# A change to a kernel

A Trainium2 kernel in Tile. Each change is traced through the code before it is run; then its result is given, and at the end why.

## The inputs

From the reference program:

~~~python
D_MODEL = 2048
BATCH = 1
SEQ = 512
DEPTH = 1
CHUNK = 64
N_META = 16
HEAD_DIM = 128
SB_HEADS = 8
FOX_HEADS = 8
SB_WIDTH = SB_HEADS * HEAD_DIM
FOX_WIDTH = FOX_HEADS * HEAD_DIM
MIX_WIDTH = SB_WIDTH + FOX_WIDTH
C_IN = 3 * SB_WIDTH + 4 * FOX_WIDTH + FOX_HEADS
Q_BLOCK = 128
PEER_HEADS = 8
PEER_TOPK = 16
N_KEYS = 128
N_EXPERTS = N_KEYS * N_KEYS
D_KEY = 256
PEER_BLOCK = 128
EPS = 1e-6
kernel_name = "hymba_sbfox_peer_block"
_drawn_inputs = setup_inputs
def setup_inputs(seed: int = 0) -> dict:
    key = jax.random.key(seed)
    ks = jax.random.split(key, 15)
    f32 = jnp.float32
    nrm = lambda k, shape, s: jax.random.normal(k, shape, f32) * s
    gain = lambda k, shape: 1.0 + 0.02 * jax.random.normal(k, shape, f32)
    return {
        "x": nrm(ks[0], (BATCH, SEQ, D_MODEL), 1.0),
        "meta_tokens": nrm(ks[1], (N_META, D_MODEL), 1.0),
        "norm_mix": gain(ks[2], (DEPTH, D_MODEL)),
        "w_in": nrm(ks[3], (DEPTH, D_MODEL, C_IN), D_MODEL ** -0.5),
        "b_forget": jax.random.uniform(ks[4], (DEPTH, FOX_HEADS), f32, 1.0, 4.0),
        "fox_q_gain": gain(ks[5], (DEPTH, HEAD_DIM)),
        "fox_k_gain": gain(ks[6], (DEPTH, HEAD_DIM)),
        "sb_out_gain": gain(ks[7], (DEPTH, SB_WIDTH)),
        "fox_out_gain": gain(ks[8], (DEPTH, FOX_WIDTH)),
        "w_out": nrm(ks[9], (DEPTH, MIX_WIDTH, D_MODEL), MIX_WIDTH ** -0.5),
        "norm_ffn": gain(ks[10], (DEPTH, D_MODEL)),
        "peer_w_query": nrm(ks[11], (DEPTH, D_MODEL, PEER_HEADS * D_KEY), D_MODEL ** -0.5),
        "peer_sub_keys": nrm(ks[12], (DEPTH, PEER_HEADS, 2, N_KEYS, D_KEY // 2), (D_KEY // 2) ** -0.5),
        "peer_u": nrm(ks[13], (DEPTH, N_EXPERTS, D_MODEL), D_MODEL ** -0.5),
        "peer_v": nrm(ks[14], (DEPTH, N_EXPERTS, D_MODEL), PEER_HEADS ** -0.5),
    }
def setup_inputs(seed=0):
    import zlib
    import numpy as np
    out = dict(_drawn_inputs(seed))
    spreads = {}
    factors = {'fox_q_gain': 4.804,
     'fox_k_gain': 4.974,
     'sb_out_gain': 8.268,
     'fox_out_gain': 15.421,
     'norm_ffn': 8.418}
    for name, (base, spread) in spreads.items():
        noise = np.random.default_rng([zlib.crc32(name.encode()), seed]).standard_normal(out[name].shape)
        drawn = base * np.exp(spread * noise) if base else spread * noise
        out[name] = __import__('jax').numpy.asarray(drawn.astype(out[name].dtype))
    for name, factor in factors.items():
        out[name] = (out[name] * factor).astype(out[name].dtype)
    return out
~~~

## The kernel

This version passes the check below. Parts that the changes do not touch are left out, as marked.

~~~python
import math
from contextlib import ExitStack
import concourse.bass as bass
import concourse.tile as tile
from concourse import mybir
from concourse.masks import make_identity
from concourse._compat import with_exitstack
F32 = mybir.dt.float32
F32R = mybir.dt.float32r
F16 = mybir.dt.float16
BF16 = mybir.dt.bfloat16
I32 = mybir.dt.int32
U32 = mybir.dt.uint32
AF = mybir.ActivationFunctionType
OP = mybir.AluOpType
AX = mybir.AxisListType
PSUM = bass.MemoryType.PSUM
DRAM = bass.MemoryType.DRAM
P = 128
T = 512
NM = 16
S = T + NM
D = 2048
KD = D // P
NH = 8
NTB = T // P
TOPK = 16
PH = 8
TD0 = 128
TD = T - TD0
# ... lines 31 to 40 stand in the diff
    def __init__(self):
        self.q = {}
    def add(self, lane, gen, wait, m=False):
        self.q.setdefault(lane, []).append([gen, wait, m])
    def busy(self, lane):
        return bool(self.q.get(lane))
    def _step(self, lane):
        t = self.q[lane][0]
        try:
            t[1], t[2] = next(t[0])
        except StopIteration:
            self.q[lane].pop(0)
            return True
        return False
    def piece(self):
        m_used = False
        for lane in list(self.q):
            if not self.q[lane]:
                continue
            if self.q[lane][0][1] > 0:
                self.q[lane][0][1] -= 1
            while self.q[lane]:
                t = self.q[lane][0]
                if t[1] > 0 or (t[2] and m_used):
                    break
                m_used = m_used or t[2]
                self._step(lane)
    def drain(self):
        while any(self.q.values()):
            for lane in list(self.q):
                if self.q[lane]:
                    self._step(lane)
@with_exitstack
def hymba_peer(ctx: ExitStack, tc: tile.TileContext, xT, w_in, w_fl, b_fg, g_mix, g_q, g_k, g_merge,
               w_out, g_ffn, w_q, keysT, uT, u, v, out, dbg=None):
    nc = tc.nc
    dbg = dbg or {}
    def pool(name, bufs=1, **kw):
        return tc.tile_pool(name=name, bufs=bufs, **kw)
    cst = ctx.enter_context(pool("cst"))
    wp = ctx.enter_context(pool("wp", 3))
    bigx = ExitStack()
    big = bigx.enter_context(pool("big", 16))
    scr = ctx.enter_context(pool("scr", 1, space=DRAM))
    psZ = ctx.enter_context(pool("psZ", 2, space=PSUM))
    g_scr = scr.tile([NGB, P, P, GB], F32, name="g_scr")
    a_scr = scr.tile([NPRE, P, TD], F32, name="a_scr")
    h_scr = scr.tile([T, D], F32, name="h_scr")
    nc.scalar.preload_act_table_set("natural_log_exp_and_others")
    ident = cst.tile([P, P], F32, name="ident")
# ... lines 91 to 97 left out
    ones = cst.tile([P, P], F32, name="ones")
# ... lines 99 to 133 left out
    gmix = cst.tile([P, KD], F32, name="gmix")
# ... lines 135 to 142 left out
    scale = 1.0 / math.sqrt(P)
    nc.vector.tensor_scalar(gqs, gq, scale, None, op0=OP.mult)
    gk = cst.tile([P, 1], F32, name="gk")
    nc.sync.dma_start(gk, g_k)
    bfg = cst.tile([NH, 1], F32, name="bfg")
    nc.sync.dma_start(bfg, b_fg)
    def rsqrt(pl, ss, n, shape, tag):
        def tl(n):
            if callable(pl):
                return pl(shape, F32, n + tag)
            return pl.tile(shape, F32, name=n + tag, tag=n, bufs=1)
        va = tl("rs_v")
        nc.scalar.activation(va, ss, AF.Identity, bias=eps[:shape[0]], scale=1.0 / n)
        y = tl("rs_y")
        t = tl("rs_t")
        nc.scalar.activation(t, va, AF.Ln)
        nc.scalar.activation(y, t, AF.Exp, scale=-0.5)
        nc.vector.tensor_tensor(t, y, y, op=OP.mult)
        nc.vector.scalar_tensor_tensor(t, va, -0.5, t, op0=OP.mult, op1=OP.mult)
        nc.vector.scalar_tensor_tensor(y, t, 1.5, y, op0=OP.add, op1=OP.mult)
        return y
    def split(hi, lo, src, lo_eng=None):
        nc.scalar.copy(hi, src)
        (lo_eng or nc.vector).tensor_tensor(lo, src, hi.bitcast(F32), op=OP.subtract)
    lanes = Lanes()
    PE = {mybir.EngineType.PE}
    psfx = ExitStack()
    mnx = ExitStack()
    mnx.enter_context(tc.manual_schedule(engines=PE))
    psF = psfx.enter_context(pool("psF", 1, space=PSUM))
    def pj(name):
        return psF.tile([P, 512], F32, name=name, tag="pj", bufs=4)
    def pmisc(name):
        return psF.tile([P, 512], F32, name=name, tag="m", bufs=1)
# ... lines 177 to 183 stand in the diff
                wl = wp.tile([P, 4, P], F32R, name=f"wl_{nm}_{hf}{qd}", tag="wl", bufs=3)
                split(wh, wl, wr[:, qd * 4:qd * 4 + 4, :], lo_eng)
                for kk in range(4):
                    k = hf * 8 + qd * 4 + kk
                    for n, (wt, ht) in enumerate(((wh, hh), (wh, hl), (wl, hh))):
                        for i, (lo, hi) in enumerate(ranges):
                            nc.tensor.matmul(ps[i][:, :hi - lo], wt[:, kk, :], ht[k][:, lo:hi],
                                             start=(k == 0 and n == 0), stop=(k == KD - 1 and n == 2))
                lanes.piece()
        return ps
# ... lines 194 to 229 stand in the diff
        with ExitStack() as actx:
            at = actx.enter_context(pool("at", 2))
# ... lines 232 to 251 stand in the diff
            nc.scalar.activation(fa_, fa_, AF.Ln, bias=1.0)
            nc.vector.scalar_tensor_tensor(fa_, fb_, 0.0, fa_, op0=OP.min, op1=OP.subtract)
            nc.vector.memset(fb_, 1.0)
            fc_ = raw.tile([NH, S], F32, name="fc", tag="raw")
            nc.vector.tensor_tensor_scan(fc_, fb_, fa_, 0.0, op0=OP.mult, op1=OP.add)
            fch = qk.tile([NH, S], F32R, name="fch")
            fcl = qk.tile([NH, S], F32R, name="fcl")
            split(fch, fcl, fc_)
            ssg = [raw.tile([P, T], F32, name=f"ssg{i}", tag="ssm", bufs=2) for i in range(2)]
            def qk_tiles(h):
                r = {}
                for nm, w in (("q", T), ("k", S)):
                    r[nm + "h"] = at.tile([P, w], F32R, name=f"{nm}h{h}", tag=nm + "h")
                    r[nm + "l"] = at.tile([P, w], F32R, name=f"{nm}l{h}", tag=nm + "l")
                return r
# ... lines 267 to 273 stand in the diff
                        nc.tensor.transpose(pm[:, b, :], vt[:, NM + b * P:NM + b * P + P], ident)
                    split(vh[:, :4, :], vl[:, :4, :], pm)
                    yield 1, True
                    pm = pmisc(f"pvm{c}")
                    nc.tensor.transpose(pm[:NM, :P], vt[:, :NM], ident)
                    split(vh[:NM, 4, :], vl[:NM, 4, :], pm[:NM, :P])
                return g()
            def v_tiles(c):
                return (at.tile([P, 5, P], F32R, name=f"vh{c}", tag="vh"),
                        at.tile([P, 5, P], F32R, name=f"vl{c}", tag="vl"))
            def finish_head(c, po):
                r = raw.tile([P, T], F32, name=f"o{c}", tag="raw")
                raws[c] = r
                nc.scalar.copy(r, po)
                sg = ssg[c // 8]
                if c % 8 == 0:
                    nc.gpsimd.tensor_tensor(sg, r, r, op=OP.mult)
                else:
                    sq = t2([P, T], F32, f"osq{c}")
                    nc.gpsimd.tensor_tensor(sq, r, r, op=OP.mult)
                    nc.gpsimd.tensor_tensor(sg, sg, sq, op=OP.add)
            def pass3(ah, al, bh, bl):
                return ((ah, bh), (ah, bl), (al, bh))
            units = [(P, 512, [(2, 0, 256), (3, 256, 256)]), (P, 384, [(1, 0, 128)]),
                     (P, 512, [(0, 0, 0)]), (NM, 512, [(4, 0, 0)])]
            def sb_att(c, q, vh, vl):
# ... lines 300 to 325 left out
                def summ(ui):
# ... lines 327 to 340 left out
                    wt = t2([P, 512], F32, f"w{c}_{ui}")
                    nc.scalar.activation(wt[:rows, :w], z[:rows, :w], AF.Exp)
                    wh = t2([P, 512], F32R, f"wh{c}_{ui}")
                    wl = t2([P, 512], F32R, f"wl{c}_{ui}")
# ... lines 345 to 348 left out
                def av(ui):
                    rows, w, blks = units[ui]
                    if ui == 0:
                        po.append(psF.tile([P, 512], F32, name=f"po{c}", tag="o", bufs=1))
                    wh, wl = wts[ui]
                    for bi, (b, off, t0) in enumerate(blks):
                        n = T - t0
                        for pi, (vv, ww) in enumerate(pass3(vh[:rows, b, :], vl[:rows, b, :], wh, wl)):
# ... lines 357 to 361 left out
                yield 2, False
                summ(0)
                yield 1, False
                av(0)
                zmm(2)
                summ(1)
                yield 1, False
                av(1)
                zmm(3)
                yield 2, False
                summ(2)
# ... lines 373 to 391 stand in the diff
                lanes.add("att", sb_att(c, q, vh, vl), 1)
            def fox_norm(h, nm, ps, rng, gn, q):
                off = rng[0][0]
                xs = []
# ... lines 396 to 404 stand in the diff
                        w = hi - lo
                        x, sq = xs[i]
                        pm = pmisc(f"pn{nm}{h}{i}")
                        nc.tensor.matmul(pm[:, :w], ones, sq[:, :w], start=True, stop=True)
                        y = rsqrt(t2, pm[:, :w], P, [P, w], f"{nm}{h}{i}")
                        nc.vector.scalar_tensor_tensor(x[:, :w], x[:, :w], gn, y, op0=OP.mult, op1=OP.mult)
                        split(q[nm + "h"][:, lo - off:hi - off], q[nm + "l"][:, lo - off:hi - off], x[:, :w])
                        if i + 1 < len(rng):
                            yield 1, True
                return g()
            def fox_att(h, q, vh, vl):
                c = 8 + h
                pts = [[at.tile([P, T - b * P], F32R, name=f"p{x}{c}{b}", tag=f"p{x}{b}", bufs=1)
                        for b in range(4)] for x in "hl"]
                pmt = [t2([NM, T], F32R, f"pm{x}{c}") for x in "hl"]
                pns = {}
                def zmm(tb):
                    wd = NM + P * (tb + 1)
                    rngs = [(0, wd)] if wd <= 512 else [(0, 272), (272, wd)]
                    zs = []
                    for ri, (lo, hi) in enumerate(rngs):
# ... lines 426 to 433 left out
                        if hi == wd:
                            nc.tensor.matmul(z[:, hi - lo - P:hi - lo], identb, mfx, start=False, stop=True,
                                             skip_group_check=True)
                    mx = at.tile([P, 4], F32, name=f"mx{c}{tb}", tag="mx", bufs=4)
                    for ri, (lo, hi) in enumerate(rngs):
                        nc.vector.reduce_max(mx[:, ri:ri + 1], zs[ri][:, :hi - lo], axis=AX.X)
                    if len(rngs) == 2:
                        nc.vector.tensor_tensor(mx[:, 0:1], mx[:, 0:1], mx[:, 1:2], op=OP.max)
                    nc.vector.tensor_scalar(mx[:, 2:3], mx[:, 0:1], -1.0, None, op0=OP.mult)
                    sm = at.tile([P, 4], F32, name=f"sm{c}{tb}", tag="sm", bufs=4)
                    pn = pns[tb] = t2([P, S], F32, f"pn{c}{tb}")
                    for ri, (lo, hi) in enumerate(rngs):
                        nc.scalar.activation(pn[:, lo:hi], zs[ri][:, :hi - lo], AF.Exp, bias=mx[:, 2:3],
                                             accum_out=sm[:, ri:ri + 1])
                    if len(rngs) == 2:
                        nc.vector.tensor_tensor(sm[:, 0:1], sm[:, 0:1], sm[:, 1:2], op=OP.add)
                    nc.vector.reciprocal(sm[:, 2:3], sm[:, 0:1])
                    nc.vector.tensor_scalar(pn[:, :wd], pn[:, :wd], sm[:, 2:3], None, op0=OP.mult)
                def tr(tb):
                    pn = pns[tb]
                    pm = pmisc(f"pt{c}{tb}")
                    for b in range(tb + 1):
                        nc.tensor.transpose(pm[:, b * P:b * P + P], pn[:, NM + b * P:NM + b * P + P], ident)
                    for b in range(tb + 1):
                        o = (tb - b) * P
                        split(pts[0][b][:, o:o + P], pts[1][b][:, o:o + P], pm[:, b * P:b * P + P])
                zmm(0)
                zmm(1)
                yield 2, True
                tr(0)
                zmm(2)
                yield 1, True
                tr(1)
                yield 1, True
                tr(2)
# ... lines 469 to 475 stand in the diff
                split(pmt[0], pmt[1], pm[:NM, :])
                yield 1, False
                po = psF.tile([P, 512], F32, name=f"po{c}", tag="o", bufs=1)
                for b in (4, 0, 1, 2, 3):
                    rows = NM if b == 4 else P
                    t0 = 0 if b == 4 else b * P
                    ph, pl_ = (pmt[0], pmt[1]) if b == 4 else (pts[0][b], pts[1][b])
                    for pi, (vv, ww) in enumerate(pass3(vh[:rows, b, :], vl[:rows, b, :], ph, pl_)):
                        f = b == 4 and pi == 0
                        nc.tensor.matmul(po[:, t0:], vv, ww, start=f, stop=True, skip_group_check=not f)
                finish_head(c, po)
            def fox_head(h):
                c = 8 + h
                q = qk_tiles(c)
                for nm, ct, rng, gn in (("q", 24 + h, QR, gqs), ("k", 32 + h, KV, gk)):
                    ps = project(w_in[ct], hh, hl, rng, f"f{nm}{h}")
                    lanes.add("misc", fox_norm(h, nm, ps, rng, gn, q), 1, True)
                ps = project(w_in[40 + h], hh, hl, KV, f"fv{h}")
                vh, vl = v_tiles(c)
                lanes.add("misc", v_natural(c, ps, vh, vl), 1, True)
# ... lines 496 to 502 stand in the diff
            for h in range(NH):
                sb_head(h)
            for h in range(NH):
                fox_head(h)
            for h in range(4):
                gate(h, t2([P, T], F32, f"ge{h}"))
            lanes.drain()
        fcx.close()
        pr = ctx.enter_context(pool("pr", 1, side="right"))
        hbn = pr.tile([P, D], F32, name="hbn")
        acc = pr.tile([P, D], F32, name="acc")
        g0 = pr.tile([P, P], F32, name="g0")
        dots = pr.tile([P, PH, TOPK], F32, name="dots")
        coef = pr.tile([P, PH, TOPK], F32, name="coef")
        idx0 = pr.tile([P, P], I32, name="idx0")
        bh, bl = [], []
        with ExitStack() as mctx:
            mg = mctx.enter_context(pool("mg", 16))
            mt = mctx.enter_context(pool("mt", 2))
            mh, ml = [None] * KD, [None] * KD
            def merge(i):
                ps = psF.tile([P, 512], F32, name=f"pgs{i}", tag="o", bufs=1)
                nc.tensor.matmul(ps, ones, ssg[i], start=True, stop=True)
                rs = rsqrt(mt, ps, NH * P, [P, T], f"g{i}")
                for h in range(NH):
                    c = i * 8 + h
                    m = mt.tile([P, T], F32, name=f"mx{c}", tag="mx", bufs=2)
                    nc.vector.scalar_tensor_tensor(m, raws[c], gmer[:, c:c + 1], rs, op0=OP.mult, op1=OP.mult)
# ... lines 531 to 547 stand in the diff
                split(a, b, hg)
                bh.append(a)
                bl.append(b)
                if c == 0:
                    nc.gpsimd.tensor_tensor(ss2, r, r, op=OP.mult)
                else:
                    sq = mt.tile([P, T], F32, name=f"s2q{c}", tag="ge")
                    nc.gpsimd.tensor_tensor(sq, r, r, op=OP.mult)
                    nc.gpsimd.tensor_tensor(ss2, ss2, sq, op=OP.add)
                def g():
                    pm = pmisc(f"ph{c}")
                    for b in range(NTB):
                        nc.tensor.transpose(pm[:, b * P:b * P + P], r[:, b * P:b * P + P], ident)
                    hn = mt.tile([P, T], F32, name=f"hn{c}", tag="hn", bufs=1)
                    nc.scalar.copy(hn, pm)
                    nc.sync.dma_start(h_scr.rearrange("(b p) (c d) -> c p b d", p=P, d=P)[c],
                                      hn.rearrange("p (b d) -> p b d", d=P))
                    yield 1, True
                    pm = pmisc(f"phg{c}")
                    nc.tensor.transpose(pm[:, :P], hg[:, :P], ident)
                    nc.scalar.copy(hbn[:, c * P:c * P + P], pm[:, :P])
                lanes.add("misc", g(), 1, True)
            first = [project(w_out[c], mh, ml, [(0, T)], f"wo{c}", hfs=(0,)) for c in range(3)]
            for c in range(KD):
                ps = project(w_out[c], mh, ml, [(0, T)], f"wo{c}", ps=first[c] if c < 3 else None,
# ... lines 573 to 587 stand in the diff
        dl = [hbd.tile([P, TD], F32R, name=f"dl{k}") for k in range(KD)]
        rtx = ExitStack()
        rtp = rtx.enter_context(pool("rtp", 1, side="right"))
        rt = [rtp.tile([P, 4, P], F32, name=f"rt{b}") for b in range(NDB)]
        res = rtp.tile([P, NTB, 3, P], F32, name="res")
# ... lines 593 to 603 stand in the diff
                lists = [(b, p) for b in range(NTB) for p in range(2)]
                for b, p in lists:
                    nc.vector.max(v1[:, b, p, 0:8], sc[p][:, b, :])
                for b, p in lists:
                    nc.vector.max_index(i1[:, b, p, 0:8], v1[:, b, p, 0:8], sc[p][:, b, :])
                for b, p in lists:
                    nc.vector.match_replace(sc[p][:, b, :], v1[:, b, p, 0:8], sc[p][:, b, :], -3e38)
                for b, p in lists:
                    nc.vector.max(v1[:, b, p, 8:16], sc[p][:, b, :])
                for b, p in lists:
                    nc.vector.max_index(i1[:, b, p, 8:16], v1[:, b, p, 8:16], sc[p][:, b, :])
                cd = qp.tile([P, NTB, TOPK, TOPK], F32, name=f"cd_{h}", tag="cd", bufs=1)
                bv = qp.tile([P, NTB, TOPK], F32, name=f"bv_{h}", tag="bv")
                bj = qp.tile([P, NTB, TOPK], U32, name=f"bj_{h}", tag="bj")
                for b in range(NTB):
                    nc.vector.tensor_tensor(cd[:, b], v1[:, b, 0, :].unsqueeze(2).to_broadcast([P, TOPK, TOPK]),
                                            v1[:, b, 1, :].unsqueeze(1).to_broadcast([P, TOPK, TOPK]), op=OP.add)
                cf = [cd[:, b].rearrange("p a b -> p (a b)") for b in range(NTB)]
# ... lines 622 to 640 left out
                for p in range(2):
                    oh = qp.tile([P, NTB * TOPK, TOPK], F32, name=f"oh_{h}{p}", tag="oh")
                    nc.vector.tensor_tensor(oh, abf[:, p].unsqueeze(2).to_broadcast([P, NTB * TOPK, TOPK]),
                                            iota16.unsqueeze(1).to_broadcast([P, NTB * TOPK, TOPK]),
                                            op=OP.is_equal)
                    ohv = oh.rearrange("p (b k) m -> p b k m", b=NTB)
                    nc.gpsimd.tensor_tensor(ohv, ohv,
                                            i1f[:, :, p, :].unsqueeze(2).to_broadcast([P, NTB, TOPK, TOPK]),
                                            op=OP.mult)
                    nc.vector.reduce_sum(res[:, :, p, hs], ohv, axis=AX.X)
                gx = qp.tile([P, NTB, TOPK], F32, name=f"gx_{h}", tag="gx")
                nc.vector.tensor_tensor(gx, bv, bv[:, :, 0:1].to_broadcast([P, NTB, TOPK]), op=OP.subtract)
                nc.scalar.activation(gx, gx, AF.Exp)
                gs = qp.tile([P, 2, NTB], F32, name=f"gs_{h}", tag="gs")
                nc.vector.reduce_sum(gs[:, 0], gx, axis=AX.X)
                nc.vector.reciprocal(gs[:, 1], gs[:, 0])
                nc.vector.tensor_tensor(res[:, :, 2, hs], gx, gs[:, 1].unsqueeze(2).to_broadcast([P, NTB, TOPK]),
                                        op=OP.mult)
            def score(c, qt, key, scs):
                z = psZ.tile([P, 512], F32, name=f"zs{c}", tag="z")
# ... lines 661 to 667 stand in the diff
                return
                yield
            for h in range(PH):
                scs = []
                for p in range(2):
                    c = 2 * h + p
                    key = qp.tile([P, P], F32, name=f"key{c}", tag="key")
# ... lines 675 to 681 stand in the diff
    gt = ctx.enter_context(pool("gt", 2))
    def gather(tab, s, nm):
        r = gt.tile([P, D], F32, name=f"{nm}{s}", tag="gr")
        nc.gpsimd.indirect_dma_start(out=r, out_offset=None, in_=tab,
                                     in_offset=bass.IndirectOffsetOnAxis(ap=idx0[:, s:s + 1], axis=0))
        return r
    def dot(s):
        def f():
            r = gather(u, s, "gu")
            tc.keep_in_program_order(nc.vector.scalar_tensor_tensor(
                r, r, 1.0, hbn, op0=OP.mult, op1=OP.mult,
                accum_out=dots[:, s // TOPK, s % TOPK:s % TOPK + 1]))
        return f
    def act(h):
        def f():
            nc.scalar.activation(coef[:, h, :], dots[:, h, :], AF.Gelu)
            nc.vector.tensor_tensor(coef[:, h, :], coef[:, h, :], g0[:, h * TOPK:h * TOPK + TOPK],
                                    op=OP.mult)
        return f
    def axpy(s):
        def f():
            r = gather(v, s, "gv")
            tc.keep_in_program_order(nc.vector.scalar_tensor_tensor(
                acc, r, coef[:, s // TOPK, s % TOPK:s % TOPK + 1], acc, op0=OP.mult, op1=OP.add))
        return f
    work = []
    for h in range(PH):
        work += [dot(h * TOPK + i) for i in range(TOPK)]
        work.append(act(h))
        work += [axpy(h * TOPK + i) for i in range(TOPK)]
    nwork = len(work)
    done = [0, 0.0]
    def advance(n):
        done[1] += n
        want = min(nwork, int(nwork * done[1] / (0.985 * (2 * P + 2 * (P - NPRE)))))
        while done[0] < want:
# ... lines 718 to 723 stand in the diff
        g = dn.tile([P, TD], F32, name=f"ga{j}", tag="ga", bufs=4)
        nc.scalar.activation(g, ps[:, :TD], AF.Gelu)
        return g
    gpl = rtx.enter_context(pool("gpl", 1, side="right"))
    def slots():
        nc.vector.scalar_tensor_tensor(idx0, res[:, 0, 0, :], float(P), res[:, 0, 1, :],
                                       op0=OP.mult, op1=OP.add)
        nc.vector.tensor_copy(g0, res[:, 0, 2, :])
        for b in range(NDB):
            pm = pmisc(f"prt{b}")
            for j in range(3):
                nc.tensor.transpose(pm[:, j * P:j * P + P], res[:, b + 1, j, :], ident)
            nc.vector.tensor_copy(rt[b][:, 0:2, :].rearrange("p a b -> p (a b)"), pm[:, :2 * P])
            g16 = gpl.tile([P, P], F16, name=f"g16_{b}", tag="g16")
            nc.scalar.activation(g16, pm[:, 2 * P:3 * P], AF.Copy, scale=GSC)
            nc.vector.tensor_copy(rt[b][:, 2, :], g16)
            nc.vector.scalar_tensor_tensor(rt[b][:, 3, :], pm[:, 2 * P:3 * P], GSC, rt[b][:, 2, :],
                                           op0=OP.mult, op1=OP.subtract)
            yield 1, True
        for blk in range(NGB):
            st = gpl.tile([P, P, GB], F32, name=f"stg{blk}", tag="stg", bufs=2)
            for q4 in range(GB // 4):
# ... lines 746 to 756 left out
                yield 1, False
                pg = pj(f"pg{blk}_{q4}")
                for q, (oi, oj) in enumerate(ohs):
# ... lines 760 to 763 left out
                nc.scalar.activation(st.rearrange("p j t -> p t j")[:, q4 * 4:q4 * 4 + 4, :],
                                     pg.rearrange("p (t j) -> p t j", j=P), AF.Copy, scale=1.0 / GSC)
            nc.sync.dma_start(g_scr[blk], st)
    lanes.add("g", slots(), 13, True)
    for j in range(NPRE):
        nc.sync.dma_start(a_scr[j], dense_a(j))
    lanes.drain()
    mnx.close()
    rtx.close()
    psfx.close()
    psO = ctx.enter_context(pool("psO", 1, space=PSUM))
# ... lines 775 to 789 stand in the diff
        return ph, pl_
    def reload_p(j):
        g = dn.tile([P, TD], F32, name=f"gb{j}", tag="ga", bufs=4)
# ... lines 793 to 804 stand in the diff
        for n in range(2):
            vh, vl = vhl[n]
            for b in range(NDB):
                bs = slice(b * P, b * P + P)
                for pi, (a, w) in enumerate(((ph, vh), (ph, vl), (pl_, vh))):
                    nc.tensor.matmul(po[n][b], a[:, bs], w, start=(first and pi == 0), stop=(last and pi == 2))
        advance(1)
    pps = {}
    for j in range(LEAD):
        pps[j] = reload_p(j)
    for c in range(P // JC):
        for half in range(2):
            po = [[psO.tile([P, 512], F32, name=f"pv{c}{half}{n}{b}", tag=f"pv{n}{b}") for b in range(NDB)]
                  for n in range(2)]
            for jj in range(JC):
                if jj % 2 == 0:
                    ja = c * JC + half * 2 + jj // 2 + LEAD
                    if ja < NPRE:
                        pps[ja] = reload_p(ja)
                    elif ja < P:
                        pps[ja] = make_p(ja, dense_a(ja))
# ... lines 826 to 831 stand in the diff
                    nc.vector.tensor_tensor(a, a, po[n][b], op=OP.add)
                    if c == P // JC - 1:
                        lo = half * H + n * 512
                        nc.sync.dma_start(out[TD0 + b * P:TD0 + b * P + P, lo:lo + 512], a)
    while done[0] < nwork:
        work[done[0]]()
        done[0] += 1
    nc.sync.dma_start(out[:P, :], acc)
def arrays_of(i):
# ... lines 841 to 844 left out
    a["xT"] = c(x.T.reshape(KD, P, S).transpose(1, 0, 2))
    w = np.asarray(i["w_in"])[0]
    a["w_in"] = c(w[:, :56 * P].reshape(KD, P, 56, P).transpose(2, 1, 0, 3))
    a["w_fl"] = c(w[:, 56 * P:].reshape(KD, P, NH).transpose(1, 0, 2))
    a["b_fg"] = c(np.asarray(i["b_forget"])[0].reshape(NH, 1))
# ... lines 850 to 878 left out
~~~

## The check

Each version is built for the chip and then run in the instruction-level simulator with its race detector on. The run must end, and the outputs must be finite and agree with the reference within bounds. A version can fail by a data race, a semaphore race, a deadlock, NaN or inf, wrong values, a read of memory that it has not written, or a refusal by the build. The simulator fills memory that was never written with NaN and refuses most reads of bytes that still belong to an earlier tile. Tile gives a tile its slot at its first write; tiles of one tag take their slots in the order in which the code first writes them, while other ready work may be reordered; a deadlock over slots is found when the kernel is built.

## Change 1, to the kernel above

~~~diff
--- before.py
+++ after.py
@@ -31,10 +31,10 @@
 NDB = TD // P
 EPS = 1e-6
 NEG = -1e30
-GB = 64
+GB = 32
 NGB = TD // GB
 GSC = 2.0 ** 15
-NPRE = 28
+NPRE = 30
 JC = 4
 LEAD = 4
 class Lanes:
@@ -177,7 +177,7 @@
     def project(wsrc, hh, hl, ranges, nm, lo_eng=None, ps=None, hfs=(0, 1)):
         ps = ps or [pj(f"pj_{nm}_{i}") for i in range(len(ranges))]
         for hf in hfs:
-            wr = wp.tile([P, KD // 2, P], F32, name=f"wr_{nm}_{hf}", tag="wr", bufs=3)
+            wr = wp.tile([P, KD // 2, P], F32, name=f"wr_{nm}_{hf}", tag="wr", bufs=2)
             nc.sync.dma_start(wr, wsrc[:, hf * 8:hf * 8 + 8, :])
             for qd in range(2):
                 wh = wp.tile([P, 4, P], F32R, name=f"wh_{nm}_{hf}{qd}", tag="wh", bufs=3)
@@ -194,36 +194,6 @@
     with ExitStack() as fctx:
         rawx = ExitStack()
         raw = rawx.enter_context(pool("raw", 16))
-        hh, hl = [], []
-        with ExitStack() as nctx:
-            npl = nctx.enter_context(pool("npl", 1))
-            xr = []
-            ssq = npl.tile([P, S], F32, name="ssq")
-            for k in range(KD):
-                t = raw.tile([P, S], F32, name=f"xr{k}", tag="raw")
-                nc.sync.dma_start(t, xT[:, k, :])
-                xr.append(t)
-                if k == 0:
-                    nc.scalar.activation(ssq, t, AF.Square)
-                else:
-                    sq = npl.tile([P, S], F32, name=f"sq{k}", tag="sq", bufs=3)
-                    nc.scalar.activation(sq, t, AF.Square)
-                    nc.vector.tensor_tensor(ssq, ssq, sq, op=OP.add)
-            rstd = npl.tile([P, S], F32, name="rstd")
-            for i in range(2):
-                c = slice(i * 264, i * 264 + 264)
-                ps = pj(f"pss{i}")
-                nc.tensor.matmul(ps[:, :264], ones, ssq[:, c], start=True, stop=True)
-                y = rsqrt(npl, ps[:, :264], D, [P, 264], f"n{i}")
-                nc.vector.tensor_copy(rstd[:, c], y)
-            for k in range(KD):
-                h = npl.tile([P, S], F32, name=f"hx{k}", tag="hx", bufs=3)
-                nc.vector.scalar_tensor_tensor(h, xr[k], gmix[:, k:k + 1], rstd, op0=OP.mult, op1=OP.mult)
-                a = big.tile([P, S], F32R, name=f"hh{k}", tag="hh")
-                b = big.tile([P, S], F32R, name=f"hl{k}", tag="hl")
-                split(a, b, h)
-                hh.append(a)
-                hl.append(b)
         KV = [(0, 264), (264, 528)]
         QR = [(NM, S)]
         raws = [None] * 16
@@ -232,20 +202,55 @@
             qk = actx.enter_context(pool("qk", 1))
             def t2(shape, dtype, name):
                 return at.tile(shape, dtype, name=name, tag="t2", bufs=15)
+            hh, hl = [], []
             flr = raw.tile([P, KD, NH], F32, name="flr", tag="raw")
             nc.sync.dma_start(flr, w_fl)
             flh = raw.tile([P, KD, NH], F32R, name="flh", tag="raw")
             fll = raw.tile([P, KD, NH], F32R, name="fll", tag="raw")
             split(flh, fll, flr)
+            ssq = raw.tile([P, S], F32, name="ssq", tag="raw")
+            rstd = raw.tile([P, S], F32, name="rstd", tag="rstd", bufs=1)
             fps = [pj(f"pfl{i}") for i in range(2)]
+            q0 = pj("pq0")
+            wq0 = {}
             for k in range(KD):
-                for n, (wt, ht) in enumerate(((flh, hh), (flh, hl), (fll, hh))):
+                if k % 8 == 0:
+                    wr = wp.tile([P, KD // 2, P], F32, name=f"wr_q0_{k}", tag="wr", bufs=2)
+                x = raw.tile([P, S], F32, name=f"xr{k}", tag="raw")
+                nc.sync.dma_start(x, xT[:, k, :])
+                if k % 8 == 0:
+                    nc.sync.dma_start(wr, w_in[0][:, k:k + 8, :])
+                if k % 4 == 0:
+                    wh = wp.tile([P, 4, P], F32R, name=f"wh_q0_{k}", tag="wh", bufs=3)
+                    wl = wp.tile([P, 4, P], F32R, name=f"wl_q0_{k}", tag="wl", bufs=3)
+                    split(wh, wl, wr[:, k % 8:k % 8 + 4, :])
+                sq = t2([P, S], F32, f"sq{k}")
+                nc.scalar.activation(sq, x, AF.Square)
+                if k == 0:
+                    nc.gpsimd.tensor_copy(ssq, sq)
+                else:
+                    nc.gpsimd.tensor_tensor(ssq, ssq, sq, op=OP.add)
+                xg = t2([P, S], F32, f"xg{k}")
+                nc.vector.tensor_scalar(xg, x, gmix[:, k:k + 1], None, op0=OP.mult)
+                a = big.tile([P, S], F32R, name=f"hh{k}", tag="hh")
+                b = big.tile([P, S], F32R, name=f"hl{k}", tag="hl")
+                split(a, b, xg)
+                hh.append(a)
+                hl.append(b)
+                for n, (wt, ft, ht) in enumerate(((wh, flh, a), (wh, flh, b), (wl, fll, a))):
+                    se = dict(start=(k == 0 and n == 0), stop=(k == KD - 1 and n == 2))
+                    nc.tensor.matmul(q0, wt[:, k % 4, :], ht[:, NM:], **se)
                     for i, (lo, hi) in enumerate(KV):
-                        nc.tensor.matmul(fps[i][:NH, :264], wt[:, k, :], ht[k][:, lo:hi],
-                                         start=(k == 0 and n == 0), stop=(k == KD - 1 and n == 2))
+                        nc.tensor.matmul(fps[i][:NH, :264], ft[:, k, :], ht[:, lo:hi], **se)
+            for i, (lo, hi) in enumerate(KV):
+                pm = pmisc(f"pss{i}")
+                nc.tensor.matmul(pm[:, :264], ones, ssq[:, lo:hi], start=True, stop=True)
+                y = rsqrt(t2, pm[:, :264], D, [P, 264], f"n{i}")
+                nc.vector.tensor_copy(rstd[:, lo:hi], y)
             fb_ = raw.tile([NH, S], F32, name="fb", tag="raw")
             for i, (lo, hi) in enumerate(KV):
-                nc.scalar.activation(fb_[:, lo:hi], fps[i][:NH, :264], AF.Identity, bias=bfg)
+                nc.vector.tensor_tensor(fb_[:, lo:hi], fps[i][:NH, :264], rstd[:NH, lo:hi], op=OP.mult)
+            nc.scalar.activation(fb_, fb_, AF.Identity, bias=bfg)
             fa_ = raw.tile([NH, S], F32, name="fa", tag="raw")
             nc.scalar.activation(fa_, fb_, AF.Abs)
             nc.scalar.activation(fa_, fa_, AF.Exp, scale=-1.0)
@@ -267,7 +272,7 @@
             def v_natural(c, ps, vh, vl):
                 vt = t2([P, S], F32, f"vt{c}")
                 for i, (lo, hi) in enumerate(KV):
-                    nc.scalar.copy(vt[:, lo:hi], ps[i][:, :264])
+                    nc.vector.tensor_tensor(vt[:, lo:hi], ps[i][:, :264], rstd[:, lo:hi], op=OP.mult)
                 def g():
                     pm = pmisc(f"pv{c}").rearrange("p (b d) -> p b d", d=P)
                     for b in range(4):
@@ -373,19 +378,21 @@
                 yield 1, False
                 av(2)
                 summ(3)
-                yield 1, False
+                yield 2, False
                 av(3)
                 finish_head(c, po[0])
             def sb_head(h):
                 c = h
                 q = qk_tiles(c)
-                ps = project(w_in[h], hh, hl, QR, f"sq{h}")
-                nc.scalar.activation(q["qh"], ps[0], AF.Copy, scale=scale)
-                nc.vector.scalar_tensor_tensor(q["ql"], ps[0], scale, q["qh"].bitcast(F32),
-                                               op0=OP.mult, op1=OP.subtract)
+                ps = project(w_in[h], hh, hl, QR, f"sq{h}") if h else [q0]
+                x = t2([P, T], F32, f"xq{c}")
+                nc.vector.scalar_tensor_tensor(x, ps[0], scale, rstd[:, NM:], op0=OP.mult, op1=OP.mult)
+                split(q["qh"], q["ql"], x)
                 ps = project(w_in[8 + h], hh, hl, KV, f"sk{h}")
+                x = t2([P, S], F32, f"xk{c}")
                 for i, (lo, hi) in enumerate(KV):
-                    split(q["kh"][:, lo:hi], q["kl"][:, lo:hi], ps[i][:, :264])
+                    nc.vector.tensor_tensor(x[:, lo:hi], ps[i][:, :264], rstd[:, lo:hi], op=OP.mult)
+                split(q["kh"], q["kl"], x)
                 ps = project(w_in[16 + h], hh, hl, KV, f"sv{h}")
                 vh, vl = v_tiles(c)
                 lanes.add("misc", v_natural(c, ps, vh, vl), 1, True)
@@ -396,9 +403,9 @@
                 for i, (lo, hi) in enumerate(rng):
                     w = hi - lo
                     x = t2([P, 512], F32, f"x{nm}{h}{i}")
-                    nc.scalar.copy(x[:, :w], ps[i][:, :w])
+                    nc.vector.tensor_tensor(x[:, :w], ps[i][:, :w], rstd[:, lo:hi], op=OP.mult)
                     sq = t2([P, 512], F32, f"xs{nm}{h}{i}")
-                    nc.scalar.activation(sq[:, :w], ps[i][:, :w], AF.Square)
+                    nc.scalar.activation(sq[:, :w], x[:, :w], AF.Square)
                     xs.append((x, sq))
                 def g():
                     for i, (lo, hi) in enumerate(rng):
@@ -469,7 +476,7 @@
                 zmm(3)
                 yield 2, True
                 tr(3)
-                yield 1, True
+                yield 2, True
                 pm = pmisc(f"ptm{c}")
                 for tb in range(NTB):
                     nc.tensor.transpose(pm[:NM, tb * P:tb * P + P], pns[tb][:, :NM], ident)
@@ -496,7 +503,8 @@
                 lanes.add("att", fox_att(h, q, vh, vl), 2)
             def gate(h, ge):
                 ps = project(w_in[48 + h], hh, hl, QR, f"fg{h}")
-                nc.scalar.activation(ge, ps[0], AF.Exp, scale=-1.0)
+                nc.vector.tensor_tensor(ge, ps[0], rstd[:, NM:], op=OP.mult)
+                nc.scalar.activation(ge, ge, AF.Exp, scale=-1.0)
                 nc.vector.tensor_scalar(ge, ge, 1.0, None, op0=OP.add)
                 nc.vector.reciprocal(ge, ge)
                 nc.gpsimd.tensor_tensor(raws[8 + h], raws[8 + h], ge, op=OP.mult)
@@ -531,17 +539,20 @@
                     mh[c] = mg.tile([P, T], F32R, name=f"mh{c}", tag="mh")
                     ml[c] = raw.tile([P, T], F32R, name=f"ml{c}", tag="raw")
                     split(mh[c], ml[c], m)
-            merge(0)
+                    yield 1, False
+            lanes.add("mrg", merge(0), 0)
             for h in range(4, NH):
                 gate(h, mt.tile([P, T], F32, name=f"ge{h}", tag="ge"))
-            merge(1)
+            lanes.drain()
+            for _ in merge(1):
+                pass
             ss2 = mt.tile([P, T], F32, name="ss2", bufs=1)
             def residual(c, ps):
                 x = mt.tile([P, T], F32, name=f"xres{c}", tag="mx", bufs=2)
                 nc.sync.dma_start(x, xT[:, c, NM:])
                 r = mt.tile([P, T], F32, name=f"h2_{c}", tag="h2")
                 nc.vector.tensor_tensor(r, ps[0], x, op=OP.add)
-                hg = mt.tile([P, T], F32, name=f"hg{c}", tag="hg")
+                hg = mt.tile([P, T], F32, name=f"hg{c}", tag="hg", bufs=1)
                 nc.vector.tensor_scalar(hg, r, gffn[:, c:c + 1], None, op0=OP.mult)
                 a = big.tile([P, T], F32R, name=f"bh{c}", tag="hh")
                 b = big.tile([P, T], F32R, name=f"bl{c}", tag="hl")
@@ -573,15 +584,8 @@
                              hfs=(1,) if c < 3 else (0, 1))
                 residual(c, ps)
             lanes.drain()
-            ps = psF.tile([P, 512], F32, name="ps2", tag="o", bufs=1)
-            nc.tensor.matmul(ps, ones, ss2, start=True, stop=True)
-            rsf = pr.tile([P, T], F32, name="rsf")
-            nc.vector.tensor_copy(rsf, rsqrt(mt, ps, D, [P, T], "f"))
-            pm = pmisc("prs")
-            nc.tensor.transpose(pm[:, :P], rsf[:, :P], ident)
-            rcol = pr.tile([P, 1], F32, name="rcol")
-            nc.vector.tensor_copy(rcol, pm[:, :1])
-            nc.scalar.activation(hbn, hbn, AF.Copy, scale=rcol)
+            ssf = pr.tile([P, T], F32, name="ssf")
+            nc.gpsimd.tensor_copy(ssf, ss2)
         rawx.close()
         hbd = ctx.enter_context(pool("hbd", 1, side="right"))
         dh = [hbd.tile([P, TD], F32R, name=f"dh{k}") for k in range(KD)]
@@ -593,11 +597,25 @@
         nc.sync.dma_start(acc, h_scr[:P, :])
         with ExitStack() as qctx:
             qp = qctx.enter_context(pool("qp", 2))
-            for k in range(KD):
-                x = qp.tile([P, TD], F32, name=f"hd{k}", tag="hd")
-                nc.gpsimd.tensor_tensor(x, bh[k][:, TD0:].bitcast(F32), bl[k][:, TD0:].bitcast(F32), op=OP.add)
-                nc.gpsimd.tensor_tensor(x, x, rsf[:, TD0:], op=OP.mult)
-                split(dh[k], dl[k], x, nc.gpsimd)
+            rcol = qp.tile([P, NTB], F32, name="rcol", bufs=1)
+            def norm2():
+                ps = psF.tile([P, 512], F32, name="ps2", tag="o", bufs=1)
+                nc.tensor.matmul(ps, ones, ssf, start=True, stop=True)
+                rsf = rsqrt(qp, ps, D, [P, T], "f")
+                yield 2, True
+                pm = pmisc("prs").rearrange("p (b t) -> p b t", t=P)
+                for b in range(NTB):
+                    nc.tensor.transpose(pm[:, b, :], rsf[:, b * P:b * P + P], ident)
+                nc.vector.tensor_copy(rcol, pm[:, :, 0])
+                nc.scalar.activation(hbn, hbn, AF.Copy, scale=rcol[:, 0:1])
+                for k in range(KD):
+                    yield 3, False
+                    x = qp.tile([P, TD], F32, name=f"hd{k}", tag="hd")
+                    nc.gpsimd.tensor_tensor(x, bh[k][:, TD0:].bitcast(F32), bl[k][:, TD0:].bitcast(F32),
+                                            op=OP.add)
+                    nc.gpsimd.tensor_tensor(x, x, rsf[:, TD0:], op=OP.mult)
+                    split(dh[k], dl[k], x, nc.gpsimd)
+            lanes.add("nrm", norm2(), 1)
             def topk(h, sc):
                 v1 = qp.tile([P, NTB, 2, TOPK], F32, name=f"v1_{h}", tag="v1")
                 i1 = qp.tile([P, NTB, 2, TOPK], U32, name=f"i1_{h}", tag="i1")
@@ -661,7 +679,8 @@
                 for b in range(NTB):
                     nc.tensor.matmul(z[:, b * P:b * P + P], qt[:, b * P:b * P + P], key, start=True, stop=True)
                 sc = qp.tile([P, NTB, P], F32, name=f"sc{c}", tag="sc", bufs=3)
-                nc.scalar.copy(sc, z.rearrange("p (b n) -> p b n", n=P))
+                for b in range(NTB):
+                    nc.scalar.activation(sc[:, b, :], z[:, b * P:b * P + P], AF.Copy, scale=rcol[:, b:b + 1])
                 scs.append(sc)
                 if len(scs) == 2:
                     topk(c // 2, scs)
@@ -675,7 +694,7 @@
                     nc.sync.dma_start(key, keysT[:, c, :])
                     ps = project(w_q[c], bh, bl, [(0, T)], f"wq{c}", nc.gpsimd)
                     qt = qp.tile([P, T], F32, name=f"qt{c}", tag="qt")
-                    nc.vector.tensor_tensor(qt, ps[0], rsf, op=OP.mult)
+                    nc.scalar.copy(qt, ps[0])
                     lanes.add("misc", score(c, qt, key, scs), 1)
             lanes.drain()
     bigx.close()
@@ -718,6 +737,7 @@
             work[done[0]]()
             done[0] += 1
     dn = ctx.enter_context(pool("dn", 1))
+    vs = ctx.enter_context(pool("vs", 2))
     def dense_a(j):
         ps = psZ.tile([P, 512], F32, name=f"pa{j}", tag="z")
         project(uT[j], dh, dl, [(0, TD)], f"u{j}", nc.gpsimd, ps=[ps])
@@ -775,15 +795,13 @@
     vp = ctx.enter_context(pool("vp", 2, side="right"))
     H = D // 2
     accd = [vp.tile([P, D], F32, name=f"accd{b}", bufs=1) for b in range(NDB)]
-    for b in range(NDB):
-        nc.sync.dma_start(accd[b], h_scr[TD0 + b * P:TD0 + b * P + P, :])
     gts = {}
     def make_p(j, g):
-        if j % 2 == 0:
-            gts[0] = vp.tile([P, NGB, 2, GB], F32, name=f"g2_{j}", tag="g2")
-            nc.sync.dma_start(gts[0], g_scr.rearrange("b i j t -> i b j t")[:, :, j:j + 2, :])
+        if j % 4 == 0:
+            gts[0] = vs.tile([P, NGB, 4, GB], F32, name=f"g4_{j}", tag="g4")
+            nc.sync.dma_start(gts[0], g_scr.rearrange("b i j t -> i b j t")[:, :, j:j + 4, :])
         gv = g.rearrange("p (b t) -> p b t", t=GB)
-        nc.vector.tensor_tensor(gv, gv, gts[0][:, :, j % 2, :], op=OP.mult)
+        nc.vector.tensor_tensor(gv, gv, gts[0][:, :, j % 4, :], op=OP.mult)
         ph = vp.tile([P, TD], F32R, name=f"ph{j}", tag="ph", bufs=LEAD + JC)
         pl_ = vp.tile([P, TD], F32R, name=f"pl{j}", tag="pl", bufs=LEAD + JC)
         split(ph, pl_, g)
@@ -793,12 +811,12 @@
         nc.sync.dma_start(g, a_scr[j])
         return make_p(j, g)
     def mm_v(j, half, pp, po, first, last):
-        vr = vp.tile([P, H], F32, name=f"vr{half}_{j}", tag="vr")
+        vr = vs.tile([P, H], F32, name=f"vr{half}_{j}", tag="vr")
         nc.sync.dma_start(vr, v.rearrange("(i j) d -> j i d", j=P)[j][:, half * H:half * H + H])
         vhl = []
         for n in range(2):
-            vh = vp.tile([P, 512], F32R, name=f"vh{half}{n}_{j}", tag="vh", bufs=3)
-            vl = vp.tile([P, 512], F32R, name=f"vl{half}{n}_{j}", tag="vl", bufs=3)
+            vh = vs.tile([P, 512], F32R, name=f"vh{half}{n}_{j}", tag="vh", bufs=3)
+            vl = vs.tile([P, 512], F32R, name=f"vl{half}{n}_{j}", tag="vl", bufs=3)
             split(vh, vl, vr[:, n * 512:n * 512 + 512], nc.gpsimd if j + LEAD < NPRE else None)
             vhl.append((vh, vl))
         ph, pl_ = pp
@@ -826,6 +844,9 @@
                         advance(2)
                 j = c * JC + jj
                 mm_v(j, half, pps[j], po, jj == 0, jj == JC - 1)
+            if c == 0 and half == 0:
+                for b in range(NDB):
+                    nc.sync.dma_start(accd[b], h_scr[TD0 + b * P:TD0 + b * P + P, :])
             for n in range(2):
                 for b in range(NDB):
                     a = accd[b][:, half * H + n * 512:half * H + n * 512 + 512]
~~~

### Trace

1. Hunks in order.
 - GB 64→32 (NGB 12) and NPRE 28→30.
 - `wr` goes from 3 to 2 bufs.
 - The old norm block goes. A fused k loop builds `hh`/`hl` from x times gain, accumulates `q0` and `fps`, and fills `rstd` (tag "rstd") afterwards.
 - `v_natural`, `sb_head`, `fox_norm` and `gate` now multiply by `rstd`.
 - `sb_att`: last `yield 1`→`yield 2`. `fox_att`: the yield after `tr(3)` goes `1, True`→`2, True`.
 - `merge` becomes a generator; `hg` gets bufs=1.
 - `ss2` is copied to `ssf`; `norm2` becomes a lane; `score` scales by `rcol`; `qt` is a plain copy.
 - New pool `vs` holds `g4`, `vr`, `vh`, `vl`; the `accd` load moves into the loop.

2. Fused loop. `wr` is loaded at k=0 and 8; `wh`/`wl` are split at k=0, 4, 8, 12 from `wr[:, k % 8:k % 8 + 4, :]`, so k=12 takes slices 4 to 7. `q0` and the two `fps` sit in three "pj" banks of four; each starts at k=0, n=0. `rstd` is a common factor per token, so applying it after the projection is exact algebra. GpSimd touches only `ssq` and `sq`, both SBUF. The vector operations with a PSUM operand have one such input each.

3. Tag "raw", 16 slots: does `flh`, live until k=15, block xr13? Slots are allocated from a free pool, and xr0's is free after its square and gain, so no cycle forms here.

4. The yields set program order, so the pieces of the fox phase must be counted. `project` calls `lanes.piece()` once per `qd`: four per call, twelve per fox head. Lane "misc" was inserted before "att", so it takes `m_used` first. Per head, with time 0 when the previous head's third projection ends: q norm is added after 4 and runs at 5; k norm runs at 9 and 10; `v_natural` is added after 12 and runs at 13 and 14. Hence "m" is taken at pieces congruent to 1, 2, 5, 9, 10 modulo 12.

5. Before the change, fox head 0, counted from its `lanes.add("att", ..., 2)`: start 2; tr0 at 4; tr1 wants 5, gets 6; tr2 with zmm(3) at 7; tr3 wants 9, gets 11; ptm at 12; the output at 13. The next head starts at 15, its own time 3, and again reaches tr3 at 11, ptm 12, output 13. The pattern is stable, below 25.

6. After the change, tr3 is at 11 again, but ptm wants 13. Pieces 13 and 14 belong to `v_natural`, so ptm goes to 15 and output to 16. Head 1 then starts at its time 6. Does the delay settle?
 - Head 1: tr0 8, tr1 11, tr2 12, tr3 15, ptm 18, output 19. Head 2 starts at 9.
 - Head 2: tr0 11, tr1 12, tr2 15, tr3 18, ptm 20, output 21. Head 3 starts at 11.
 - Head 3: tr0 15, tr1 16, tr2 18, tr3 20, ptm 23, output 24. Head 4 starts at 14.
 - Head 4: tr0 16, tr1 18, tr2 19, tr3 23, ptm wants 25, which is congruent to 1; 25 and 26 are taken; ptm 27, output 28.
 It does not settle. The visible yields of `sb_att` add to 10 with its starting wait, so head 0 starts clean; part of that generator is left out, but a start one piece later still reaches tr3 at 11.

7. What runs at 25 and 26 of head 4's clock? `v_natural` of fox head 6, whose third projection ends at 24. It writes `vh` by `split(vh[:, :4, :], vl[:, :4, :], pm)`. `v_tiles` allocates from `at`, `pool("at", 2)`, tag "vh" with no override: two slots, held by fox 4 and fox 5. Fox 4's `vh` is last read by the output matmuls at 28. The split for head 6 therefore waits for them.

8. Is there an escape? That split is the reader of `pm`, tag "m" with bufs=1. At 26 `pvm` needs the same bank, so it waits for the split. `ptm` of fox 4 at 27 is the next "m" tile in code order and waits behind `pvm`. `split(pmt[0], pmt[1], pm[:NM, :])` needs ptm, and the first output matmul (b == 4) reads `pmt`. Cycle: head 6's vh slot → head 4's output → `pmt` → ptm → "m" → pvm → head 6's split → vh slot. Tiles of one tag are first written in code order, so reordering other work cannot break it; `manual_schedule` on PE only tightens it.

9. Does the same reuse bite earlier? For fox 3, `v_natural` of head 5 runs at 25 and the output is at 24, so it is one piece clear. The q write of head 5 at 17 precedes fox 3's zmm(3) at 18, but that split reads SBUF `x`, its PSUM tile being released by `rsqrt`, so it merely waits.

10. `hg` bufs=1: for c<3, `hfs=(1,)` gives two pieces. g(0) runs its halves at pieces 1 and 2 of project 1, before `residual(1)` rewrites `hg`. This is just enough.

11. `merge(0)` has nine steps over sixteen gate pieces, then a drain. `rcol` is written at piece 3 of project 0, and `score(0)` is queued after piece 4.

12. `make_p` is called with j in sequence, so `g4` reloads at multiples of four. `accd` is loaded after the first half's matmuls and before the first add. The dense phase gains 32 KiB in `vs` and loses 32 KiB of `stg`. The `qp` total cannot be formed, since `cst` and parts of `topk` are left out.

13. Ranking: the slot cycle of steps 6 to 8 holds on every schedule, because it follows from code order within the tags "m" and "vh". Nothing else traced fails. The forecast is a deadlock, found when the kernel is built, caused by the extra piece after `tr(3)`.

Verdict before the run: it deadlocks (chance of passing: 8 in 100).

### Result

The version deadlocked.

~~~text
DeadlockException: Deadlock detected!
Tile vh14_7531 (needed by I-7564, InstTensorCopy from kernel.py::165) is waiting for a slot of tag 'vh' of pool 'at' (bufs=2); all of that tag's slots are held by vh12_6557, vh13_7038.
Tile wr_fv7_0_7853 (needed by I-7854, InstDMACopy from kernel.py::181) is waiting for a slot of tag 'wr' of pool 'wp' (bufs=2); all of that tag's slots are held by wr_fk7_0_7654, wr_fk7_1_7766.
Tile pvm14_7582 (needed by I-7583, InstMatmult from kernel.py::283) is waiting for a slot of tag 'm' of pool 'psF' (bufs=1); all of that tag's slots are held by pv14_7559.
Tile wh_fk7_01_7698 (needed by I-7700, InstTensorCopy from kernel.py::165) is waiting for a slot of tag 'wh' of pool 'wp' (bufs=3); all of that tag's slots are held by wh_fk7_00_7656, wh_fq7_10_7588, wh_fq7_11_7611.
If the tiles on a line above must be live at the same time, raise bufs= for their tag or give some of them another tag.
  line 896, in kernel: with tile.TileContext(nc) as tc:
~~~

## Trying a fix

Steps 6 to 8 found it. In the message, `vh14` (fox 6) waits for slots held by `vh12` and `vh13`, and `pvm14` waits for tag 'm', held by `pv14`. The cause is `yield 2, True` after `tr(3)`; restoring 1 puts `ptm` at piece 12 without another `vh` slot.

~~~diff
--- before.py
+++ after.py
@@ -477,5 +477,5 @@
                 yield 2, True
                 tr(3)
-                yield 2, True
+                yield 1, True
                 pm = pmisc(f"ptm{c}")
                 for tb in range(NTB):
~~~

With the wait at 1, `tr(3)` at piece 11 is followed by `ptm` at 12 and the output at 13; the next head starts at its own 3 and repeats this, so no delay accumulates before 25. The patch adds no space. The risk is a second fault in the later phases that the deadlock hid: `hg` with one slot or the `norm2` lane. Steps 10 to 12 found no such fault. Chance of passing: 85 in 100.

The patched version passed the check.

The run confirms that the one restored wait is enough and that the spaces left open fit; the patched version was not run on a chip. It cures the fault by program order and gives up only the extra piece between `tr(3)` and `ptm`. The rest of the change stays, `yield 2, False` in `sb_att` included. More slots for 'vh' and 'vl' in `v_tiles` were another place, since the split writes both, but would cost space and leave the drift.

## Why change 1 failed

The deciding rule, first writes of one tag in code order, comes from the check's terms: a new tile whose slot is held waits for the holder's last reader, and that reader must not need a write that is itself held behind the waiting one. Here it needs `ptm`, which comes after `pvm` in the tag 'm', and the only bank of that tag stays held until the waiting split has read it. Before the change `yield 1, True` let each fox head issue its output one piece after its successor was queued, long before the values two heads on were split into the same slot. The 'wr' and 'wh' lines of the message likely only follow.

On a chip. The build stops while the instructions are being ordered, so no program exists and nothing reaches a chip.

The trace in hindsight. The forecast of a deadlock was right, and steps 5 to 8 decided it. A recount gives the same start times and the same pieces for head 4. The message also bears out step 9: c=13 found its slot, and the first blocked head is c=14.

Step 6 counts the last stick-breaking head from the visible yields of `sb_att`; part of that generator is left out, and a start one piece later would give the same pieces from `tr(3)` of head 0 on. Step 12 leaves the `qp` total open; the patched version passed with those pools untouched, so their space suffices. Its pass also shows no second fault behind the deadlock, as steps 10 to 12 expected.

To carry over. When a yield count in a lane scheduler changes, recount several successive heads, not only the first. Where the last reader of a two-slot tile comes to be issued after the write two heads on, check that nothing the reader needs is held behind that write, such as a single PSUM bank; without such a tie the write merely waits, as in step 9.
